# A change to a kernel

A Trainium2 kernel in raw Bass. Each change is traced through the code before it is run; then its result is given, and at the end why.

## The inputs

From the reference program:

~~~python
D_MODEL = 1024
BATCH = 1
SEQ = 256
DEPTH = 2
GRID_W = 64
CTX_LEN = 256
EPS = 1e-6
F32 = jnp.float32
SSD_HEADS = 8
SSD_HEAD_DIM = 64
SSD_INNER = SSD_HEADS * SSD_HEAD_DIM
SSD_GROUPS = 2
SSD_STATE = 128
SSD_CHUNK = 128
SSD_CONV = 3
SSD_GN = SSD_GROUPS * SSD_STATE
SSD_XB = SSD_INNER + SSD_GN
SSD_CONV_DIM = SSD_XB + SSD_GN
ATTN_HEADS = 8
ATTN_KV_HEADS = 2
ATTN_HEAD_DIM = 64
ATTN_Q_PER_KV = ATTN_HEADS // ATTN_KV_HEADS
ATTN_INNER = ATTN_HEADS * ATTN_HEAD_DIM
ATTN_KV_INNER = ATTN_KV_HEADS * ATTN_HEAD_DIM
ATTN_BLOCK = 128
ATTN_SCALE = ATTN_HEAD_DIM ** -0.5
ROPE_THETA = 10000.0
ROPE_AXIS_DIM = ATTN_HEAD_DIM // 2
HY_WIDTH = 512
HY_CONV = 3
HY_BANDS = 16
HY_EMB = 1 + 2 * HY_BANDS
HY_HIDDEN = 64
HY_FAST_DECAY_PCT = 0.3
HY_SLOW_DECAY_PCT = 1.5
HY_TARGET = 1e-2
D_MIX = SSD_INNER + ATTN_INNER + HY_WIDTH
D_FF = ((8 * D_MODEL // 3 + 255) // 256) * 256
N_MOD = 6
OFF_K = 0
OFF_V = OFF_K + ATTN_KV_INNER
OFF_XB = OFF_V + ATTN_KV_INNER
~~~

The reference program's inputs, by name, type and shape:

~~~text
x: float32 [1, 256, 1024]
c: float32 [1, 1024]
ctx: float32 [1, 256, 1024]
c_ctx: float32 [1024]
w_mod: float32 [2, 1024, 6144]
b_mod: float32 [2, 6144]
norm1_g: float32 [2, 1024]
w_in: float32 [2, 1024, 3856]
ssd_conv_w: float32 [2, 3, 1024]
ssd_conv_b: float32 [2, 1024]
ssd_a_log: float32 [2, 2, 8]
ssd_dt_bias: float32 [2, 2, 8]
ssd_d: float32 [2, 8]
ssd_norm_g: float32 [2, 512]
q_norm_g: float32 [2, 64]
k_norm_g: float32 [2, 64]
attn_norm_g: float32 [2, 512]
hy_conv_w: float32 [2, 3, 1536]
hy_conv_b: float32 [2, 1536]
hy_w1: float32 [2, 33, 64]
hy_b1: float32 [2, 64]
hy_freq: float32 [2, 64]
hy_w2: float32 [2, 64, 64]
hy_b2: float32 [2, 64]
hy_w3: float32 [2, 64, 1024]
hy_bias: float32 [2, 512]
hy_norm_g: float32 [2, 512]
w_out: float32 [2, 1536, 1024]
norm2_g: float32 [2, 1024]
w_gu: float32 [2, 1024, 5632]
w_down: float32 [2, 2816, 1024]
final_g: float32 [1024]
~~~

## The kernel

This version passes the check below. Parts that the changes do not touch are left out, as marked.

~~~python
import numpy as np
import concourse.bass as bass
from concourse import mybir
from contextlib import ExitStack
F32 = mybir.dt.float32
F32R = mybir.dt.float32r
ACT = mybir.ActivationFunctionType
ALU = mybir.AluOpType
AX_X = mybir.AxisListType.X
P = 128
D = 1024
L = 256
T = 2 * L
DEPTH = 2
KD = D // P
EPS = 1e-6
HEADS, HD = 8, 64
QKW = (HEADS + 2) * HD
GN = 256
NFREQ = 4
DFF = 2816
MODB = 6 * KD
CW = 256
OFF_K, OFF_XB, OFF_DT, OFF_C, OFF_Q, OFF_Z, OFF_HY = 0, 256, 1024, 1040, 1296, 1808, 2320
V_BMOD, V_N1, V_N2, V_SSDG, V_ATTG, V_HYG, V_SCB, V_HCB, V_FIN = 0, 48, 56, 64, 68, 72, 76, 84, 96
NA = 104
V_SCW, V_HCW, V_C, V_CC = NA, NA + 24, NA + 60, NA + 68
NB = 76
NV = NA + NB
W_IN = ([("xbc", OFF_XB + CW * i, i) for i in range(3)] + [("xbc", OFF_C, 3)]
# ... lines 31 to 33 left out
FFN = [(0, 6), (6, 5)]
STAGES = [("in", 15, 15), ("out", 8, 4), ("gu0", 12, 12), ("down0", 8, 4), ("gu1", 10, 10), ("down1", 8, 4)]
def plan():
    at, g, q = {}, 0, 0
    for l in range(DEPTH):
        for name, chunks, pairs in STAGES:
            at[l, name] = (g, q)
            g, q = g + chunks, q + pairs
    return at
PLAN = plan()
SMALL_LOADS = 48
CONV_CHUNKS = sum(kind in ("xbc", "hy") for kind, _, _ in W_IN)
CONV_BANK = (5, 6, 7, 0)
PV_BEFORE = (0, 8 * T // P)
def ffn_at(l, part):
    return l * sum(n for _, n in FFN) + sum(n for _, n in FFN[:part])
def constants():
# ... lines 51 to 76 left out
    row, col = np.repeat(np.arange(L // 64), 64).astype(f4), np.tile(np.arange(64), L // 64).astype(f4)
    ar, ac = (row[:, None] * freq).astype(np.float64), (col[:, None] * freq).astype(np.float64)
    rc = np.concatenate([np.cos(ar), np.cos(ar), np.cos(ac), np.cos(ac)], axis=1)
    rs = np.concatenate([-np.sin(ar), np.sin(ar), -np.sin(ac), np.sin(ac)], axis=1)
    rope = np.stack([rc, rs]).reshape(2, 2, P, 64).transpose(2, 0, 1, 3)
    return {"sq": sq, "fwd": fwd, "inv": inv, "feats": feats, "decay": decay, "rope": rope}
def backbone(nc, x, c, ctx_in, c_ctx, w_mod, b_mod, norm1_g, w_in, ssd_conv_w, ssd_conv_b, ssd_a_log,
# ... lines 84 to 86 left out
    with ExitStack() as stack:
        base = (nc.sbuf_base + 63) // 64 * 64
        KB = 1024
        def at(name, kb, shape, dt=F32):
            return nc.alloc_sbuf_tensor_at(name, [P] + shape, dt, offset=base + int(kb * KB))
        def sem(name):
            return stack.enter_context(nc.semaphore(name))
        xT = at("xT", 0, [KD, T])
        h_hi, h_lo = at("h_hi", 16, [KD, T], F32R), at("h_lo", 32, [KD, T], F32R)
        f_hi, f_lo = at("f_hi", 48, [12, T], F32R), at("f_lo", 72, [12, T], F32R)
        w_raw = at("w_raw", 96, [2, 8 * CW])
        w_hi, w_lo = at("w_hi", 112, [2, 8 * CW], F32R), at("w_lo", 128, [2, 8 * CW], F32R)
        m_raw = at("m_raw", 144, [2, 8 * CW])
        qk = at("qk", 160, [4, QKW])
        v_nat = at("v_nat", 170, [4, 2 * HD])
# ... lines 102 to 108 left out
        c_rope = at("c_rope", 197, [2, 2, HD])
        vecT = at("vecT", 198, [DEPTH, NV])
        modv = at("modv", 199.5, [DEPTH, MODB, 2])
        amod = at("amod", 200.25, [DEPTH, 2, KD, 2])
        qkg = at("qkg", 200.5, [DEPTH, 2, HD])
        wdt = at("wdt", 201.5, [8, 16])
        wdt_hi, wdt_lo = at("wdt_hi", 202, [8, 16], F32R), at("wdt_lo", 202.5, [8, 16], F32R)
        bc16 = at("bc16", 203, [DEPTH, 3, 16])
        cact = at("cact", 203.5, [KD, 2])
        hyc = at("hyc", 203.625, [4])
        (dtr, dab, dmx, dt, adt, cs, ncs, tot, wst, ecs, etot) = (
            at(n, 203.75 + 0.25 * i, [4, 16]) for i, n in enumerate(
                ("dtr", "dab", "dmx", "dt", "adt", "cs", "ncs", "tot", "wst", "ecs", "etot")))
        st4 = at("st4", 206.5, [4])
# ... lines 123 to 134 left out
        x_nat = at("x_nat", 16, [4, D])
        stag = at("stag", 32, [DEPTH, 2, P])
        y_nat = at("y_nat", 16, [2, D])
        y_fin = at("y_fin", 32, [KD, L])
# ... lines 139 to 160 left out
        ps = stack.enter_context(nc.psum_tensor("ps", [P, 8, 512], F32))
        MOD, STAT = 4, 5
        ident, ones, trif, trib = (c_sq[:, i, :] for i in range(4))
        w_full = [sem("w_full0"), sem("w_full1")]
        w_hi_done, w_split = sem("w_hi_done"), sem("w_split")
        w_used = sem("w_used")
        pair_free = [sem("pair_free0"), sem("pair_free1")]
        m_full = [sem("m_full0"), sem("m_full1")]
# ... lines 169 to 173 left out
        ffn_hi, ffn_lo = sem("ffn_hi"), sem("ffn_lo")
        reached = {e: sem(f"{e}_reached") for e in ("pe", "act", "dve")}
        S = {name: sem(name) for name in (
            "x_transposed", "xT_ready", "vec_transposed", "cact_ready",
# ... lines 178 to 188 left out
        class Program:
            def __init__(self, eng, me):
                self.eng, self.me = eng, me
                self.made, self.seen, self.points = {}, {}, 0
            def sig(self, ins, name):
                self.made[name] = self.made.get(name, 0) + 1
                ins.then_inc(S[name], 1)
            def after(self, name, k=1):
                self.seen[name] = self.seen.get(name, 0) + k
                self.eng.wait_ge(S[name], self.seen[name])
            def own(self, name):
                self.eng.wait_ge(S[name], self.made[name])
            def link(self, ins):
                self.sig(ins, f"{self.me}_link")
            def settle(self):
                self.own(f"{self.me}_link")
            def chain(self, ins):
                self.link(ins)
                self.settle()
            def barrier(self):
                self.points += 1
                self.eng.drain().then_inc(reached[self.me], 1)
                for e in ("pe", "act", "dve"):
                    if e != self.me:
                        self.eng.wait_ge(reached[e], self.points)
        def tokens(l):
            return T if l == 0 else L
        def tile_orders(d):
            return (2, 3, 0, 1) if d == 0 else (3, 2, 1, 0)
        def per_head(src, t, d):
            return src[:, t, 8 * d:8 * d + 8].unsqueeze(2).to_broadcast([P, 8, HD])
        def heads(ap):
            return ap.rearrange("p (h d) -> p h d", d=HD)
        block = stack.enter_context(nc.Block())
        @block.sync
        def _(sp):
            sp.dma_start(x_nat[:, 0:2, :], x[0].rearrange("(t p) d -> p t d", p=P)).then_inc(x_full, 16)
            sp.dma_start(x_nat[:, 2:4, :], ctx_in[0].rearrange("(t p) d -> p t d", p=P)).then_inc(x_full, 16)
            for dst, src in ((c_sq, k_sq), (c_fwd, k_fwd), (c_inv, k_inv), (c_rope, k_rope)):
                sp.dma_start(dst[:], src).then_inc(consts_full, 16)
            def load_mod(m, i=0):
                if m >= 2:
                    sp.wait_ge(mod_done, i * 2 + m - 1)
                src = w_mod[m // 24].rearrange("(k p) n -> p k n", p=P)
                sp.dma_start(m_raw[:, m % 2, :].rearrange("p (k n) -> p k n", n=CW),
                             src[:, :, bass.ds(i * (2 * CW) + (m % 24) * CW, CW)]).then_inc(m_full[m % 2], 16)
            def load_w(g, src, nk, step=0):
                if g >= 2:
                    sp.wait_ge(w_split, step + (g - 1))
                sp.dma_start(w_raw[:, g % 2, 0:nk * CW].rearrange("p (k n) -> p k n", n=CW), src)\
                    .then_inc(w_full[g % 2], 16)
            def load_small(l):
                for dst, src in ((t_w1[0:33, :], hy_w1[l]), (t_w2[0:64, :], hy_w2[l]), (t_w3[0:64, :], hy_w3[l]),
                                 (hyc[0:64, 0:1], hy_b1[l].rearrange("(p o) -> p o", o=1)),
                                 (hyc[0:64, 1:2], hy_freq[l].rearrange("(p o) -> p o", o=1)),
                                 (hyc[0:64, 2:3], hy_b2[l].rearrange("(p o) -> p o", o=1)),
                                 (t_hyb[0:1, :], hy_bias[l].rearrange("(o n) -> o n", o=1)),
                                 (t_feats[0:33, :], k_feats), (t_decay[:], k_decay)):
                    sp.dma_start(dst, src).then_inc(hyw_full, 16)
                sp.dma_start(wdt[:], w_in[l].rearrange("(k p) n -> p k n", p=P)[:, :, OFF_DT:OFF_DT + 16])\
                    .then_inc(wdt_full, 16)
            for l in range(DEPTH):
                if l == 1:
                    for e in ("pe", "act", "dve"):
                        sp.wait_ge(reached[e], 8)
                load_small(l)
                m = 0
                if l == 0:
                    for m in range(8):
                        load_mod(m)
                m = 8
                src = w_in[l].rearrange("(k p) n -> p k n", p=P)
                g = PLAN[l, "in"][0]
                for j, (kind, col, idx) in enumerate(W_IN):
                    load_w(g + j, src[:, :, col:col + CW], 8)
                    if l == 0:
                        load_mod(m + j)
                if l == 0:
                    load_mod(23)
                g = PLAN[l, "out"][0]
                src = w_out[l].rearrange("(k p) n -> p k n", p=P)
                with sp.Fori(0, 2) as i:
                    for j in range(4):
                        load_w(g + j, src[:, 6 * (j % 2):6 * (j % 2) + 6, bass.ds(i * (2 * CW) + (j // 2) * CW, CW)], 6, i * 4)
                if l == 0:
                    load_mod(24)
                    load_mod(25)
                m = 26
                for part, (c0, n) in enumerate(FFN):
                    g = PLAN[l, f"gu{part}"][0]
                    src = w_gu[l].rearrange("(k p) n -> p k n", p=P)
                    with sp.Fori(0, n) as i:
                        for j in range(2):
                            load_w(g + j, src[:, :, bass.ds(i * CW + (c0 * CW + j * DFF), CW)], 8, i * 2)
                            if l == 0:
                                load_mod(m + j, i)
                    m += 2 * n
                    g = PLAN[l, f"down{part}"][0]
                    src = w_down[l].rearrange("(k p) n -> p k n", p=P)
                    with sp.Fori(0, 2) as i:
                        for j in range(4):
                            k0 = 2 * c0 + n * (j % 2)
                            load_w(g + j, src[:, k0:k0 + n, bass.ds(i * (2 * CW) + (j // 2) * CW, CW)], n, i * 4)
            sp.wait_ge(S["y_nat_ready"], 1)
            sp.dma_start(out[0].rearrange("(t p) d -> p t d", p=P), y_nat[:]).then_inc(out_stored, 16)
            sp.wait_ge(out_stored, 16)
        @block.gpsimd
        def _(pool):
            def split(g, nk):
                pool.wait_ge(w_full[g % 2], 16 * (g // 2 + 1))
                if g >= 2:
                    pool.wait_ge(w_used, g - 1)
                n = nk * CW
                nc.gpsimd.tensor_copy(w_hi[:, g % 2, 0:n], w_raw[:, g % 2, 0:n]).then_inc(w_hi_done, 1)
                pool.wait_ge(w_hi_done, g + 1)
                nc.gpsimd.tensor_tensor(w_lo[:, g % 2, 0:n], w_raw[:, g % 2, 0:n],
                                        w_hi[:, g % 2, 0:n].bitcast(F32), ALU.subtract).then_inc(w_split, 1)
            for l in range(DEPTH):
                pool.wait_ge(wdt_full, 16 * (l + 1))
                nc.gpsimd.tensor_copy(wdt_hi[:], wdt[:]).then_inc(wdt_hi_done, 1)
                pool.wait_ge(wdt_hi_done, l + 1)
                nc.gpsimd.tensor_tensor(wdt_lo[:], wdt[:], wdt_hi[:].bitcast(F32), ALU.subtract).then_inc(wdt_split, 1)
                g = PLAN[l, "in"][0]
                for j in range(len(W_IN)):
                    split(g + j, 8)
                for stage, loops, body, nk in (("out", 2, 4, 6), ("gu0", 6, 2, 8), ("down0", 2, 4, 6),
                                               ("gu1", 5, 2, 8), ("down1", 2, 4, 5)):
                    g = PLAN[l, stage][0]
                    for j in range(loops * body):
                        split(g + j, nk)
        @block.tensor
        def _(pe):
            mm, transpose = nc.tensor.matmul, nc.tensor.transpose
            p = Program(pe, "pe")
            h_at = [0]
            def mod(m, i=0):
                o = (m // 24) * 2 * MODB + 4 * (m % 24)
                pe.wait_ge(m_full[m % 2], i * 16 + 16 * (m // 2 + 1))
                for j in range(2):
                    for k in range(KD):
                        last = mm(ps[:, MOD, bass.ds(i * 8 + (o + 2 * j), 2)],
                                  m_raw[:, m % 2, k * CW + j * P:k * CW + (j + 1) * P],
                                  cact[:, k, :], start=(k == 0), stop=(k == KD - 1))
                last.then_inc(mod_done, 1)
            def product(g, q, first, final, nk, k0, n, hi, lo, step=0, half=0, token_tiles=None):
                pe.wait_ge(w_split, step + (g + 1))
                if first and q >= 2:
                    pe.wait_ge(pair_free[q % 2], half + q // 2)
                b, s = 2 * (q % 2), g % 2
                if token_tiles is None:
                    for j in range(2):
                        o = ps[:, b + j, 0:n]
                        for k in range(nk):
                            w = slice(k * CW + j * P, k * CW + (j + 1) * P)
                            mm(o, w_hi[:, s, w], hi[:, k0 + k, 0:n], start=first and k == 0, stop=False)
                            mm(o, w_hi[:, s, w], lo[:, k0 + k, 0:n], start=False, stop=False)
                            last = mm(o, w_lo[:, s, w], hi[:, k0 + k, 0:n], start=False, stop=final and k == nk - 1)
                else:
                    for t in range(token_tiles):
                        o = ps[:, b + t // 2, (t % 2) * CW:(t % 2 + 1) * CW]
                        tok = slice(t * P, (t + 1) * P)
                        for k in range(nk):
                            w = slice(k * CW, (k + 1) * CW)
                            mm(o, hi[:, k, tok], w_hi[:, s, w], start=(k == 0), stop=False)
                            mm(o, hi[:, k, tok], w_lo[:, s, w], start=False, stop=False)
                            last = mm(o, lo[:, k, tok], w_hi[:, s, w], start=False, stop=(k == nk - 1))
                last.then_inc(w_used, 1)
            def project(l, stage, nk, n):
                g0, q0 = PLAN[l, stage]
                with pe.Fori(0, 2) as i:
                    for j in range(4):
                        product(g0 + j, q0 + j // 2, j % 2 == 0, j % 2 == 1, nk, nk * (j % 2), n, f_hi, f_lo,
                                step=i * 4, half=i)
            def stats(n):
                for k in range(KD):
                    p.after("squares")
                    p.sig(mm(ps[:, STAT, 0:n], ones, sqr[:, k % 2, 0:n], start=(k == 0), stop=(k == KD - 1)), "square_summed")
            def to_features(nat, tiles):
                for f in range(4):
                    for t in range(tiles):
                        last = transpose(ps[:, f, t * P:(t + 1) * P], nat[:, t, f * P:(f + 1) * P], ident)
                    p.sig(last, "feat_psum")
# ... lines 371 to 378 left out
            pe.wait_ge(small_full, 16 * SMALL_LOADS)
            for l in range(DEPTH):
                transpose(ps[:, 6, l * NV:l * NV + NA], stag[0:NA, l, 0, :], ident[0:NA, 0:NA])
                last = transpose(ps[:, 6, l * NV + NA:(l + 1) * NV], stag[0:NB, l, 1, :], ident[0:NB, 0:NB])
            p.sig(last, "vec_transposed")
            p.after("cact_ready")
            for l in range(DEPTH):
                n = tokens(l)
                tiles = n // P
# ... lines 388 to 398 left out
                p.after("taps_ready")
                for b, col, src in ((0, 0, t_sum), (1, P, t_sum), (2, 4 * P, t_diff), (3, 3 * P, t_diff), (6, 5 * P, t_sum)):
                    for t in range(2):
                        last = mm(ps[:, b, :], c_fwd[:, t, col:col + P], src[:, t, :], start=(t == 0), stop=(t == 1))
                p.sig(last, "spectra_psum")
                if l == 0:
# ... lines 405 to 417 left out
                p.sig(last, "dt_psum")
                g0, q0 = PLAN[l, "in"]
                for j, (kind, col, idx) in enumerate(W_IN):
                    wide = T if kind == "xbc" and idx < 3 else n
                    product(g0 + j, q0 + j, True, True, 8, 0, wide, h_hi, h_lo,
                            token_tiles={"z": tiles, "q": tiles, "kv": 4}.get(kind))
                    if l == 0:
                        mod(8 + j)
# ... lines 426 to 468 left out
                for d in range(2):
                    for s, t in enumerate(tile_orders(d)):
                        if s > 0:
                            p.after("state_ready")
# ... lines 473 to 493 left out
                units = [(t, u) for t in range(tiles) for u in range(8)]
                for i in range(len(units) + 2):
                    if i < len(units):
                        t, u = units[i]
                        j, b = u % 2, u // 2
                        k0, keys = (0, T) if t < 2 else (L, L)
                        row = slice(64 * j, 64 * j + 64)
                        p.sig(mm(ps[:, i % 2, 0:keys], qT[row, b, t * P:(t + 1) * P], kT[row, k0:k0 + keys],
                                 start=True, stop=True), "scores")
                    if 1 <= i <= len(units):
                        t, u = units[i - 1]
                        p.after("probs_ready")
                        for kk in range(4 if t < 2 else 2):
                            last = transpose(ps[:, 2 + (i - 1) % 2, kk * P:(kk + 1) * P], prob[:, (i - 1) % 2, kk * P:(kk + 1) * P], ident)
                        p.sig(last, "probT_psum")
                    if i >= 2:
                        t, u = units[i - 2]
                        if u == 0 and t >= 2:
                            p.after("o_ready")
                        j, b = u % 2, u // 2
                        p.after("probT_ready")
                        nk, v0 = (4, 0) if t < 2 else (2, 2)
                        o = ps[:, 6 + t % 2, (b + 4 * j) * HD:(b + 4 * j + 1) * HD]
                        for kk in range(nk):
                            last = mm(o, probT[:, i % 2, kk * P:(kk + 1) * P], v_nat[:, v0 + kk, j * HD:(j + 1) * HD],
                                      start=(kk == 0), stop=(kk == nk - 1))
                        p.sig(last, "pv_done")
                p.after("o_ready", min(tiles, 2))
# ... lines 522 to 552 left out
                m = 26
                for part, (c0, cnt) in enumerate(FFN):
                    g0, q0 = PLAN[l, f"gu{part}"]
                    with pe.Fori(0, cnt) as i:
                        for j in range(2):
                            product(g0 + j, q0 + j, True, True, 8, 0, n, h_hi, h_lo, step=i * 2, half=i)
                            if l == 0:
                                mod(m + j, i)
                    m += 2 * cnt
                    pe.wait_ge(ffn_lo, ffn_at(l, part) + cnt)
                    project(l, f"down{part}", cnt, n)
                p.barrier()
            stats(L)
# ... lines 566 to 571 left out
        def _(act):
            A = nc.scalar.activation
            p = Program(act, "act")
            loads = []
            for l in range(DEPTH):
                for row, v, cnt in ((V_BMOD, b_mod[l], 48), (V_N1, norm1_g[l], 8), (V_N2, norm2_g[l], 8),
                                    (V_SSDG, ssd_norm_g[l], 4), (V_ATTG, attn_norm_g[l], 4), (V_HYG, hy_norm_g[l], 4),
# ... lines 579 to 585 left out
                    loads.append((stag[row - NA:row - NA + 8, l, 1, :], v.rearrange("(j p) -> j p", p=P)))
                for dst, v, cnt in ((bc16[:, l, 0, 0:8], ssd_dt_bias[l, 0], 8), (bc16[:, l, 0, 8:16], ssd_dt_bias[l, 1], 8),
                                    (bc16[:, l, 1, 0:8], ssd_a_log[l, 0], 8), (bc16[:, l, 1, 8:16], ssd_a_log[l, 1], 8),
                                    (bc16[:, l, 2, 0:8], ssd_d[l], 8), (qkg[:, l, 0, :], q_norm_g[l], HD),
                                    (qkg[:, l, 1, :], k_norm_g[l], HD)):
                    loads.append((dst, v.rearrange("(o h) -> o h", o=1).to_broadcast([P, cnt])))
            assert len(loads) == SMALL_LOADS, len(loads)
            for dst, src in loads:
                act.dma_start(dst, src).then_inc(small_full, 16)
            def norm(n, src):
                for k in range(KD):
                    if k >= 2:
                        p.after("square_summed")
                    p.sig(A(sqr[:, k % 2, 0:n], src[:, k, 0:n], ACT.Square), "squares")
                p.after("square_summed", 2)
                p.chain(A(lnt[:, 0:n], ps[:, STAT, 0:n], ACT.Ln, scale=1.0 / D, bias=eps1[:, 0:1]))
                p.sig(A(rstd[:, 0:n], lnt[:, 0:n], ACT.Exp, scale=-0.5), "rstd_ready")
            def round_h(n):
                for k in range(KD):
                    p.after("hm_ready")
                    p.sig(A(h_hi[:, k, 0:n], hm[:, k % 2, 0:n], ACT.Copy), "h_hi_ready")
            def round_features(l, blk0, gcol, n):
                for f in range(4):
                    p.after("feat_psum")
                    p.sig(A(f_hi[:, blk0 + f, 0:n], ps[:, f, 0:n], ACT.Identity, scale=vecT[:, l, gcol + f:gcol + f + 1]), "f_hi_ready")
            def token_rms(nat, scratch, tiles, name):
                for t in range(tiles):
                    p.chain(A(scratch, nat[:, t, :], ACT.Square, accum_out=st4[:, t:t + 1]))
                p.chain(A(st4[:, 0:tiles], st4[:, 0:tiles], ACT.Ln, scale=1.0 / 512, bias=eps1[:, 0:1]))
                p.sig(A(st4[:, 0:tiles], st4[:, 0:tiles], ACT.Exp, scale=-0.5), name)
            for k in range(KD):
                p.after("x_transposed")
                p.sig(A(xT[:, k, :], ps[:, k % 4, :], ACT.Copy), "xT_ready")
            p.after("vec_transposed")
            p.link(A(vecT[:].rearrange("p l v -> p (l v)"), ps[:, 6, 0:DEPTH * NV], ACT.Copy))
            act.wait_ge(small_full, 16 * SMALL_LOADS)
            for l in range(DEPTH):
                p.link(A(bc16[:, l, 1, :], bc16[:, l, 1, :], ACT.Exp))
            p.settle()
            A(cact[:, :, 0], vecT[:, 0, V_C:V_C + 8], ACT.Silu)
            p.sig(A(cact[:, :, 1], vecT[:, 0, V_CC:V_CC + 8], ACT.Silu), "cact_ready")
            for l in range(DEPTH):
                n = tokens(l)
                tiles = n // P
                p.barrier()
                for i in range(2):
                    p.after("arg_ready")
                    p.sig(A(t_h[0:64, i, :], t_arg[0:64, :], ACT.Sin), "sine_ready")
                p.barrier()
                norm(T, xT)
                round_h(T)
                g0, q0 = PLAN[l, "in"]
                waiting = None
                for j, (kind, col, idx) in enumerate(W_IN):
                    g, q = g0 + j, q0 + j
                    b = 2 * (q % 2)
                    if kind in ("xbc", "hy"):
                        act.wait_ge(w_used, g + 1)
                        for jj in range(2):
                            blk = 2 * idx + jj
                            if kind == "xbc":
                                wide = T if idx < 3 else n
                                dst, wc, bc = xbc[:, blk, 0:wide], V_SCW + 8 + blk, V_SCB + blk
                            else:
                                wide = n
                                dst = (hyv, x1, x0)[blk // 4][:, blk % 4, 0:n]
                                wc, bc = V_HCW + 12 + blk, V_HCB + blk
                            A(dst, ps[:, b + jj, 0:wide], ACT.Identity, scale=vecT[:, l, wc:wc + 1],
                              bias=vecT[:, l, bc:bc + 1]).then_inc(conv_init, 1)
                    if waiting is not None:
                        wq, wi, ww = waiting
                        act.wait_ge(pair_free[wq % 2], wq // 2 + 1)
                        p.link(A(xbc[:, 2 * wi:2 * wi + 2, 0:ww], xbc[:, 2 * wi:2 * wi + 2, 0:ww], ACT.Silu))
                    waiting = (q, idx, T if idx < 3 else n) if kind == "xbc" else None
                    if kind == "z":
                        act.wait_ge(w_used, g + 1)
                        for bb in range(tiles // 2):
                            last = A(zs[:, 2 * bb:2 * bb + 2, idx * CW:(idx + 1) * CW],
                                     ps[:, b + bb, :].rearrange("p (t n) -> p t n", t=2), ACT.Silu)
                        last.then_inc(pair_free[q % 2], 1)
                p.barrier()
                p.after("dt_abs")
                p.chain(A(dmx[:], dab[:], ACT.Exp, scale=-1.0))
                p.sig(A(dt[:], dmx[:], ACT.Ln, bias=1.0), "softplus_tail")
                for t in range(4):
                    p.after("xs_transposed")
                    p.sig(A(xsn[:, t, :], ps[:, t, :], ACT.Copy), "xsn_ready")
                p.after("decays_arg")
                A(wst[:], wst[:], ACT.Exp)
                A(ecs[:], cs[:], ACT.Exp)
                A(etot[:], tot[:], ACT.Exp)
                p.after("g_cst_psum")
                A(gT[:, :, 0:tiles, :], ps[:, 0:2, 0:n].rearrange("p g (t s) -> p g t s", s=P), ACT.Copy)
                p.sig(A(csT[0:16, 0:n], ps[0:16, 5, 0:n], ACT.Copy), "g_cst_ready")
                for h in range(HEADS):
                    p.after("diff_ready")
# ... lines 682 to 689 left out
                for t in range(4):
                    p.after("heads_transposed")
                    if t < tiles:
                        A(qT[:, :, t * P:(t + 1) * P], ps[:, t % 2, :].rearrange("p (b n) -> p b n", b=4), ACT.Copy)
                    p.sig(A(kT[:, t * P:(t + 1) * P], ps[:, 2 + t % 2, 0:P], ACT.Copy), "qkT_ready")
                for i in range(8 * tiles):
                    t, u = i // 8, i % 8
                    keys = T if t < 2 else L
                    c8 = (t % 2) * 8 + u
                    p.after("row_max")
                    if i >= 2:
                        p.after("probT_psum")
                    if u == 0 and t >= 2:
                        p.after("o_ready")
                    p.sig(A(prob[:, i % 2, 0:keys], ps[:, i % 2, 0:keys], ACT.Exp, bias=sm[:, 0, c8:c8 + 1],
                            accum_out=sm[:, 1, c8:c8 + 1]), "probs_ready")
                p.after("probT_psum", 2)
                p.after("o_ready", min(tiles, 2))
                token_rms(onat, prob[:, 0, :], tiles, "o_rms")
                round_features(l, 4, V_ATTG, n)
                p.barrier()
                for t in range(tiles):
                    p.after("vx_transposed")
                    p.sig(A(vn[:, t, :], ps[:, t, :], ACT.Copy), "vn_ready")
                p.after("yhy_part", n // L)
                for k in range(4):
                    if k:
                        p.after("hy_summed")
                    p.sig(A(hsq[:, 0:n], yhy[:, k, 0:n], ACT.Square), "hy_sq")
                p.after("hy_summed")
                p.chain(A(hsq[:, 0:n], ps[:, STAT, 0:n], ACT.Ln, scale=1.0 / 512, bias=eps1[:, 0:1]))
                p.sig(A(hrs[:, 0:n], hsq[:, 0:n], ACT.Exp, scale=-0.5), "hy_rms")
                for k in range(4):
                    p.after("yhy_normed")
                    p.sig(A(f_hi[:, 8 + k, 0:n], yhy[:, k, 0:n], ACT.Identity, scale=vecT[:, l, V_HYG + k:V_HYG + k + 1]), "f_hi_ready")
                p.barrier()
                p.barrier()
                norm(n, xT)
                round_h(n)
                for part, (c0, cnt) in enumerate(FFN):
                    g0, q0 = PLAN[l, f"gu{part}"]
                    bg = 2 * (q0 % 2)
                    with act.Fori(0, cnt) as i:
                        act.wait_ge(w_used, i * 2 + (g0 + 1))
                        A(gate[:, :, 0:n], ps[:, bg:bg + 2, 0:n], ACT.Silu).then_inc(pair_free[q0 % 2], 1)
                        act.wait_ge(pair_free[(q0 + 1) % 2], i + ((q0 + 1) // 2 + 1))
                        A(f_hi[:, bass.ds(i * 2, 2), 0:n], hidden[:, :, 0:n], ACT.Copy).then_inc(ffn_hi, 1)
                p.barrier()
            norm(L, xT)
        @block.vector
        def _(dve):
            V = nc.vector
            TT, TS, STT = V.tensor_tensor, V.tensor_scalar, V.scalar_tensor_tensor
            p = Program(dve, "dve")
            def modulated(l, which, n):
                p.after("rstd_ready")
                def rest(k):
                    p.after("h_hi_ready")
                    p.sig(TT(h_lo[:, k, 0:n], hm[:, k % 2, 0:n], h_hi[:, k, 0:n].bitcast(F32), ALU.subtract), "h_ready")
                for k in range(KD):
                    if k >= 2:
                        rest(k - 2)
                        p.own("h_ready")
                    p.chain(TT(hf[:, k % 2, 0:n], xT[:, k, 0:n], rstd[:, 0:n], ALU.mult))
                    for s in range(n // L):
                        ins = TS(hm[:, k % 2, s * L:(s + 1) * L], hf[:, k % 2, s * L:(s + 1) * L],
                                 amod[:, l, which, k, s:s + 1], modv[:, l, 24 * which + k, s:s + 1], ALU.mult, ALU.add)
                    p.sig(ins, "hm_ready")
                rest(KD - 2)
                rest(KD - 1)
            def split_features(l, blk0, gcol, n):
                for f in range(4):
                    p.after("feat_psum")
                    p.after("f_hi_ready")
                    STT(out=f_lo[:, blk0 + f, 0:n], in0=ps[:, f, 0:n], scalar=vecT[:, l, gcol + f:gcol + f + 1],
                        in1=f_hi[:, blk0 + f, 0:n].bitcast(F32), op0=ALU.mult, op1=ALU.subtract)
            def read_mod(l, b0, b1):
                o = l * 2 * MODB
                src = ps[:, MOD, o:o + 2 * MODB].rearrange("p (b s) -> p b s", s=2)
                for s in range(2):
                    p.link(TT(modv[:, l, b0:b1, s], src[:, b0:b1, s], vecT[:, l, V_BMOD + b0:V_BMOD + b1], ALU.add))
                p.settle()
            def scale_mod(l, which):
                for s in range(2):
                    p.link(STT(out=amod[:, l, which, :, s], in0=modv[:, l, 24 * which + 8:24 * which + 16, s], scalar=1.0,
                               in1=vecT[:, l, V_N1 + 8 * which:V_N1 + 8 * which + 8], op0=ALU.add, op1=ALU.mult))
                p.settle()
            def residual(l, stage, gate_blk, n):
                g0, q0 = PLAN[l, stage]
                with dve.Fori(0, 2) as i:
                    for pr in range(2):
                        q = q0 + pr
                        b = 2 * (q % 2)
                        dve.wait_ge(w_used, i * 4 + (g0 + 2 * pr + 2))
                        for jj in range(2):
                            blk = 2 * pr + jj
# ... lines 786 to 792 left out
            p.after("cact_ready")
            for l in range(DEPTH):
                p.link(TS(bc16[:, l, 1, :], bc16[:, l, 1, :], -1.0, None, ALU.mult))
                p.link(TS(qkg[:, l, 0, :], qkg[:, l, 0, :], HD ** -0.5, None, ALU.mult))
            p.settle()
            for l in range(DEPTH):
                n = tokens(l)
                tiles = n // P
                p.barrier()
                for i in range(2):
                    p.after("filt_psum")
                    p.chain(TS(t_arg[0:64, :], ps[0:64, 6 + i, 0:L], hyc[0:64, 2 * i:2 * i + 1], hyc[0:64, 1:2], ALU.add, ALU.mult))
                    p.chain(TS(t_k[0:64, :], t_arg[0:64, :], 0.15915494309189535, 12582912.0, ALU.mult, ALU.add))
                    p.chain(TS(t_k[0:64, :], t_k[0:64, :], 12582912.0, None, ALU.subtract))
                    for part in (6.28125, 1.9350051879882812e-03, 3.0199159819567e-07):
                        p.chain(STT(out=t_arg[0:64, :], in0=t_k[0:64, :], scalar=-part, in1=t_arg[0:64, :], op0=ALU.mult, op1=ALU.add))
                    p.sig(TS(t_arg[0:64, :], t_arg[0:64, :], 3.1415925, -3.1415925, ALU.min, ALU.max), "arg_ready")
                p.after("filt_psum")
# ... lines 811 to 815 left out
                p.link(TT(t_sum[:], t_filt[:, :, 0:512], t_filt[:, :, 512:1024], ALU.add))
                p.link(TT(t_diff[:], t_filt[:, :, 0:512], t_filt[:, :, 512:1024], ALU.subtract))
                p.settle()
                p.sig(TT(t_sum[0:1, 0, :], t_sum[0:1, 0, :], t_hyb[0:1, :], ALU.add), "taps_ready")
# ... lines 820 to 822 left out
                if l == 0:
                    dve.wait_ge(mod_done, 8)
                    read_mod(0, 0, 16)
                else:
                    dve.wait_ge(mod_done, 48)
                    read_mod(1, 0, MODB)
# ... lines 829 to 832 left out
                p.link(TT(dtr[:], ps[:, 6, 0:64].rearrange("p (t i) -> p t i", i=16),
                          bc16[:, l, 0:1, :].to_broadcast([P, 4, 16]), ALU.add))
                g0, q0 = PLAN[l, "in"]
                blocks = l * 2 * CONV_CHUNKS
                for j, (kind, col, idx) in enumerate(W_IN):
                    g, q = g0 + j, q0 + j
                    b = 2 * (q % 2)
                    if kind in ("xbc", "hy"):
                        wide = T if kind == "xbc" and idx < 3 else n
                        cols = []
                        for jj in range(2):
                            blk = 2 * idx + jj
                            dst = xbc[:, blk, 0:wide] if kind == "xbc" else (hyv, x1, x0)[blk // 4][:, blk % 4, 0:n]
                            w0, w2 = (V_SCW + blk, V_SCW + 16 + blk) if kind == "xbc" else (V_HCW + blk, V_HCW + 24 + blk)
                            cols.append((dst.rearrange("p (s t) -> p s t", t=L),
                                         ps[:, b + jj, 0:wide].rearrange("p (s t) -> p s t", t=L), w0, w2))
# ... lines 849 to 857 left out
                        ins.then_inc(pair_free[q % 2], 1)
                        if kind == "hy" and 2 <= idx < 4:
                            dve.wait_ge(pair_free[q % 2], q // 2 + 1)
                            s = slice(2 * (idx - 2), 2 * (idx - 2) + 2)
                            TT(hyv[:, s, 0:n], hyv[:, s, 0:n], x1[:, s, 0:n], ALU.mult)
                    elif kind in ("kv", "q"):
                        dve.wait_ge(w_used, g + 1)
                        for bb in range(2 if kind == "kv" else tiles // 2):
                            src = ps[:, b + bb, :].rearrange("p (t n) -> p t n", t=2)
                            tt = slice(2 * bb, 2 * bb + 2)
                            if kind == "kv":
                                V.tensor_copy(v_nat[:, tt, :], src[:, :, 128:256])
                                ins = V.tensor_copy(qk[:, tt, 512:QKW], src[:, :, 0:128])
                            else:
                                ins = V.tensor_copy(qk[:, tt, idx * CW:(idx + 1) * CW], src)
                        ins.then_inc(pair_free[q % 2], 1)
                if l == 0:
# ... lines 875 to 888 left out
                p.link(TS(ncs[:], cs[:], -1.0, None, ALU.mult))
                p.sig(TT(wst[:], tot[:], cs[:], ALU.subtract), "decays_arg")
                p.after("xs_transposed", 4)
                V.tensor_copy(bnat[:, 0:2, :], ps[:, 5, :].rearrange("p (t n) -> p t n", t=2))
# ... lines 893 to 924 left out
                for d in range(2):
                    for s, t in enumerate(tile_orders(d)):
                        if s > 0 and t < tiles:
                            p.after("yoff_psum")
                            p.chain(TT(heads(xw[:]), heads(ps[:, 6, :]), per_head(ecs, t, d), ALU.mult))
# ... lines 930 to 1060 left out
                for part, (c0, cnt) in enumerate(FFN):
# ... lines 1062 to 1064 left out
                    with dve.Fori(0, cnt) as i:
                        dve.wait_ge(pair_free[q0 % 2], i + (q0 // 2 + 1))
                        dve.wait_ge(w_used, i * 2 + (g0 + 2))
                        TT(hidden[:, :, 0:n], gate[:, :, 0:n], ps[:, bu:bu + 2, 0:n], ALU.mult).then_inc(pair_free[(q0 + 1) % 2], 1)
                        dve.wait_ge(pair_free[(q0 + 1) % 2], i + ((q0 + 1) // 2 + 1))
                        dve.wait_ge(ffn_hi, i + (f0 + 1))
                        TT(f_lo[:, bass.ds(i * 2, 2), 0:n], hidden[:, :, 0:n],
                           f_hi[:, bass.ds(i * 2, 2), 0:n].bitcast(F32), ALU.subtract).then_inc(ffn_lo, 1)
                        dve.wait_ge(ffn_lo, i + (f0 + 1))
                    residual(l, f"down{part}", 40, n)
# ... lines 1075 to 1084 left out
_INS = ["x", "c", "ctx", "c_ctx", "w_mod", "b_mod", "norm1_g", "w_in", "ssd_conv_w", "ssd_conv_b", "ssd_a_log",
# ... lines 1086 to 1088 left out
_CONSTS = ["sq", "fwd", "inv", "feats", "decay", "rope"]
def kernel(**inputs):
# ... lines 1091 to 1095 left out
    for name, a in [(n, inputs[n]) for n in _INS] + [(f"const_{n}", tables[n].astype(np.float32)) for n in _CONSTS]:
        a = np.ascontiguousarray(a)
        arrays[f"in_{name}_dram"] = a
        args.append(nc.dram_tensor(f"in_{name}_dram", a.shape, mybir.dt.from_np(a.dtype), kind="ExternalInput").ap())
    args.append(nc.dram_tensor("out_0_dram", (1, L, D), F32, kind="ExternalOutput").ap())
# ... lines 1101 to 1104 left out
~~~

## The check

Each version is built for the chip and then run in the instruction-level simulator with its race detector on. The run must end, and the outputs must be finite and agree with the reference within bounds. A version can fail by a data race, a semaphore race, a deadlock, NaN or inf, wrong values, a read of memory that it has not written, or a refusal by the build. The simulator fills memory that was never written with NaN and refuses most reads of bytes that still belong to an earlier tile.

## Change 1, to the kernel above

~~~diff
--- before.py
+++ after.py
@@ -247,8 +247,12 @@
                     sp.dma_start(dst, src).then_inc(hyw_full, 16)
                 sp.dma_start(wdt[:], w_in[l].rearrange("(k p) n -> p k n", p=P)[:, :, OFF_DT:OFF_DT + 16])\
                     .then_inc(wdt_full, 16)
+            def load_in(l, j):
+                load_w(PLAN[l, "in"][0] + j, w_in[l].rearrange("(k p) n -> p k n", p=P)[:, :, W_IN[j][1]:W_IN[j][1] + CW], 8)
             for l in range(DEPTH):
                 if l == 1:
+                    load_in(1, 0)
+                    load_in(1, 1)
                     for e in ("pe", "act", "dve"):
                         sp.wait_ge(reached[e], 8)
                 load_small(l)
@@ -257,10 +261,9 @@
                     for m in range(8):
                         load_mod(m)
                 m = 8
-                src = w_in[l].rearrange("(k p) n -> p k n", p=P)
-                g = PLAN[l, "in"][0]
-                for j, (kind, col, idx) in enumerate(W_IN):
-                    load_w(g + j, src[:, :, col:col + CW], 8)
+                for j in range(len(W_IN)):
+                    if l == 0 or j >= 2:
+                        load_in(l, j)
                     if l == 0:
                         load_mod(m + j)
                 if l == 0:
@@ -294,15 +297,13 @@
             sp.wait_ge(out_stored, 16)
         @block.gpsimd
         def _(pool):
-            def split(g, nk):
-                pool.wait_ge(w_full[g % 2], 16 * (g // 2 + 1))
-                if g >= 2:
-                    pool.wait_ge(w_used, g - 1)
-                n = nk * CW
-                nc.gpsimd.tensor_copy(w_hi[:, g % 2, 0:n], w_raw[:, g % 2, 0:n]).then_inc(w_hi_done, 1)
-                pool.wait_ge(w_hi_done, g + 1)
-                nc.gpsimd.tensor_tensor(w_lo[:, g % 2, 0:n], w_raw[:, g % 2, 0:n],
-                                        w_hi[:, g % 2, 0:n].bitcast(F32), ALU.subtract).then_inc(w_split, 1)
+            def split(g, nk, step=0):
+                h = nk // 2
+                for part, (a, b) in enumerate(((0, h * CW), (h * CW, nk * CW))):
+                    pool.wait_ge(w_hi_done, step * 2 + (2 * g + part + 1))
+                    last = nc.gpsimd.tensor_tensor(w_lo[:, g % 2, a:b], w_raw[:, g % 2, a:b],
+                                                   w_hi[:, g % 2, a:b].bitcast(F32), ALU.subtract)
+                last.then_inc(w_split, 1)
             for l in range(DEPTH):
                 pool.wait_ge(wdt_full, 16 * (l + 1))
                 nc.gpsimd.tensor_copy(wdt_hi[:], wdt[:]).then_inc(wdt_hi_done, 1)
@@ -314,8 +315,9 @@
                 for stage, loops, body, nk in (("out", 2, 4, 6), ("gu0", 6, 2, 8), ("down0", 2, 4, 6),
                                                ("gu1", 5, 2, 8), ("down1", 2, 4, 5)):
                     g = PLAN[l, stage][0]
-                    for j in range(loops * body):
-                        split(g + j, nk)
+                    with pool.Fori(0, loops) as i:
+                        for j in range(body):
+                            split(g + j, nk, i * body)
         @block.tensor
         def _(pe):
             mm, transpose = nc.tensor.matmul, nc.tensor.transpose
@@ -613,6 +615,12 @@
                     p.chain(A(scratch, nat[:, t, :], ACT.Square, accum_out=st4[:, t:t + 1]))
                 p.chain(A(st4[:, 0:tiles], st4[:, 0:tiles], ACT.Ln, scale=1.0 / 512, bias=eps1[:, 0:1]))
                 p.sig(A(st4[:, 0:tiles], st4[:, 0:tiles], ACT.Exp, scale=-0.5), name)
+            def round_w(g, step=0, half=0):
+                act.wait_ge(w_full[g % 2], half * 16 + 16 * (g // 2 + 1))
+                if g >= 2:
+                    act.wait_ge(w_used, step + (g - 1))
+                for a in (0, 4 * CW):
+                    A(w_hi[:, g % 2, a:a + 4 * CW], w_raw[:, g % 2, a:a + 4 * CW], ACT.Copy).then_inc(w_hi_done, 1)
             for k in range(KD):
                 p.after("x_transposed")
                 p.sig(A(xT[:, k, :], ps[:, k % 4, :], ACT.Copy), "xT_ready")
@@ -632,6 +640,8 @@
                     p.after("arg_ready")
                     p.sig(A(t_h[0:64, i, :], t_arg[0:64, :], ACT.Sin), "sine_ready")
                 p.barrier()
+                if l == 0:
+                    round_w(0)
                 norm(T, xT)
                 round_h(T)
                 g0, q0 = PLAN[l, "in"]
@@ -639,6 +649,7 @@
                 for j, (kind, col, idx) in enumerate(W_IN):
                     g, q = g0 + j, q0 + j
                     b = 2 * (q % 2)
+                    round_w(g + 1)
                     if kind in ("xbc", "hy"):
                         act.wait_ge(w_used, g + 1)
                         for jj in range(2):
@@ -723,6 +734,16 @@
                     p.after("yhy_normed")
                     p.sig(A(f_hi[:, 8 + k, 0:n], yhy[:, k, 0:n], ACT.Identity, scale=vecT[:, l, V_HYG + k:V_HYG + k + 1]), "f_hi_ready")
                 p.barrier()
+                def round_stage(stage):
+                    g0 = PLAN[l, stage][0]
+                    last = l == DEPTH - 1 and stage == "down1"
+                    with act.Fori(0, 1 if last else 2) as i:
+                        for j in range(4):
+                            round_w(g0 + j + 1, i * 4, i * 2)
+                    if last:
+                        for j in range(4, 7):
+                            round_w(g0 + j + 1)
+                round_stage("out")
                 p.barrier()
                 norm(n, xT)
                 round_h(n)
@@ -730,10 +751,13 @@
                     g0, q0 = PLAN[l, f"gu{part}"]
                     bg = 2 * (q0 % 2)
                     with act.Fori(0, cnt) as i:
+                        round_w(g0 + 1, i * 2, i)
                         act.wait_ge(w_used, i * 2 + (g0 + 1))
                         A(gate[:, :, 0:n], ps[:, bg:bg + 2, 0:n], ACT.Silu).then_inc(pair_free[q0 % 2], 1)
+                        round_w(g0 + 2, i * 2, i)
                         act.wait_ge(pair_free[(q0 + 1) % 2], i + ((q0 + 1) // 2 + 1))
                         A(f_hi[:, bass.ds(i * 2, 2), 0:n], hidden[:, :, 0:n], ACT.Copy).then_inc(ffn_hi, 1)
+                    round_stage(f"down{part}")
                 p.barrier()
             norm(L, xT)
         @block.vector
~~~

### Trace

1. Hunks, in order.
 - sync: new `load_in(l, j)`. At `l == 1`, chunks `j` = 0 and 1 are loaded before the `reached` waits of 8. The loop skips them later. Touches `w_raw`, `w_full`, `w_split`.
 - gpsimd `split`: loses `w_full`, `w_used` and the copy into `w_hi`. It subtracts in two parts behind `w_hi_done`, with one `w_split`.
 - gpsimd stages after "in": Python loops become `pool.Fori`.
 - scalar: `round_w` copies `w_raw` to `w_hi` in two 4*CW halves, each incrementing `w_hi_done`.
 - scalar calls: `round_w(0)` before `norm` at l = 0, `round_w(g + 1)` in the "in" loop, `round_stage` for "out" and each "down", and two calls per gu trip.

2. Chunk numbers from `STAGES`. Layer 0: in 0-14, out 15-22, gu0 23-34, down0 35-42, gu1 43-52, down1 53-60. Layer 1 adds 61: in 61-75, out 76-83, gu0 84-95, down0 96-103, gu1 104-113, down1 114-121.

3. Is each chunk rounded once, in order?
 - Layer 0: `round_w(0)`, then the in loop gives 1..15. "out" with g0 = 15 gives 16-19 at i = 0 and 20-23 at i = 1. gu0 gives 24+2i and 25+2i, so 24..35 by i = 5. down0 gives 36..43, gu1 44..53, down1 54..61.
 - Layer 1: no `round_w(0)`, since 61 is done. In gives 62..76, out 77..84, gu0 85..96, down0 97..104, gu1 105..114. The last down1 runs `Fori(0, 1)` for 115..118, then `range(4, 7)` for 119..121.
 - All 122 appear once, with none beyond the last.

4. Wait values in `round_w`. `w_full[g % 2]` must reach `half * 16 + 16 * (g // 2 + 1)`.
 - Chunk 20 is g = 16 at i = 1: half = 2, so 32 + 144 = 176. Directly, 16*(20//2+1) = 176.
 - Chunk 35 is g = 25, i = 5: 80 + 208 = 288, and 16*18 = 288.
 - `w_used` for chunk 35 is 10 + 24 = 34, so product 33, the last user of that slot, is finished.

5. Pool counts. Scalar adds 2 per chunk. Pool waits `step * 2 + (2 * g + part + 1)`. For chunk 19 (g = 15, i = 1, body 4) that is 8+31 = 39 and 40, which equal 2*19+1 and 2*19+2. Halves: for nk = 8 both cut at 4*CW. For nk = 6 the first part ends at 3*CW, and for nk = 5 at 2*CW; both lie inside the first scalar half. The second part waits for both halves.

6. The pool lost `w_full` and `w_used`. Can `w_lo` be overwritten under a matmul? `pool.wait_ge(w_hi_done, ...)` is met only by scalar copies issued after `act.wait_ge(w_used, step + (g - 1))`, which also covers product g-2's reads of `w_lo`. The same chain carries the DMA arrival. Product g-2 had itself waited on `w_split` of g-2, so the pool's reads of the old `w_hi` are over too.

7. `w_split` now rides only on the second subtract. Does it cover the first? The Trainium skill's GPSIMD page says each core begins instruction N+1 after its own share of N, and completion needs all eight cores with their writes drained. Thus completion of the second includes the first. The two write different columns and neither reads the other's result, so that page's warning about cross-core reads does not bite.

8. Scalar always rounds 8*CW, even for chunks of 6 or 5 blocks. Are the tail bytes written? Slots 0 and 1 were filled whole by the nk = 8 chunks 0..14. The tail holds an older chunk's finite numbers, whose `w_full` was waited for. The next overwrite, `load_w(g + 2)`, waits for `w_split` of g, behind both scalar halves. The matmuls use only `nk` blocks, so stale tails never enter a product.

9. Deadlock at the start: `round_w(0)` needs chunk 0, behind `load_mod(7)`, which waits `mod_done` 6. PE's mod calls there are partly left out, but the printed `if l == 0:` stands directly after `spectra_psum`, and mod needs only `m_full` and `cact`. Were `stats` ahead of them, scalar would block it; the printed placement points to mod first. That hidden body is the one small uncertainty.

10. In loop, trip j: `round_w(g + 1)` waits for product g-1, before chunk g's bank is emptied. Product g-1 needs chunk g-1 rounded (trip j-2) and pair q-3 freed (trip j-3 on scalar, with vector work needing only its `conv_init`). Sync needs `mod_done` 7+j before load j+1, that is mod(6+j), after product j-2. Trip 14: chunk 15 sits behind `load_mod(23)`, needing 22 mods; mod(21) follows product 13. No cycle.

11. "out": scalar now stays between two formerly adjacent barriers. Chunk 17 needs product 15. Is PE's "out" in that window, its lines being partly left out? After the second barrier `norm(n, xT)` reads `xT` with no other wait, so the residual addition, and hence "out", must precede that barrier. Chunk 23 needs product 21 and a load behind `load_mod(25)`, which wants 24 mods. Mod(23) is loaded before "out". This closes, subject to PE's unseen mod(23) position, which vector's modulation reads bound.

12. gu0 trip i: round 24+2i (needs product 22+2i), gate SiLU after product 23+2i, whose chunk was rounded one step earlier, then round 25+2i (needs product 23+2i, just waited for). Vector's `w_used` of 25+2i needs product 24+2i, whose chunk is already rounded. Sync's loads need mods 24+2i and 25+2i, both from before this trip. At i = 5, chunk 35 is loaded by down0's first `load_w` after `w_split` 34. The loop turns freely; gu1 does likewise with odd g0 = 43.

13. Layer crossing: scalar rounds 61 before its eighth barrier. Under the old order sync would load it only after `reached` 8; the diff moves `load_in(1, 0)` ahead. Chunk 61 waits `w_split` 60 and chunk 62 waits 61, both layer 0 splits. The pool's split of 61 waits for `wdt`, loaded after the barrier, but only `load_in(1, 2)` needs `w_split` 62, and it comes after `load_small(1)`. `w_raw` was already in continuous use by prefetch, so early loading takes no new space.

14. Operands: scalar reads SBUF F32 and writes F32R with `ACT.Copy`, as `h_hi` is made; the subtract uses that very `w_hi`, so hi plus lo still rebuilds the weight. Local names `g0` and `last` inside `round_stage` do not leak. Nested `i * 2 * 16` is ordinary register arithmetic.

15. Forecast: every count matches and no cycle appears. The riskiest new access is scalar's pre-barrier round of chunk 61, closed by `load_in(1, 0)` standing before the `reached` waits. The residual risk is a hang in a left-out PE line.

Verdict before the run: it passes the check (chance of passing: 88 in 100).

### Result

The version passed the check.

## Why change 1 passed

A near version deadlocked:

~~~text
DeadlockException: Deadlock detected!
simulate(): machine quiescent with 17 timeline(s) still parked — deadlock:
  core 0 I-4299: parked on SemWait { wait: SyncWait { sync_type: semaphore, id: 122, ant_name: Some("act_reached"), wait_mode: sem_ge_imm, wait_value: Some(8), wait_reg: None }, receive_overhead_ns: 12 }
  core 0 I-452: parked on SemWait { wait: SyncWait { sync_type: semaphore, id: 122, ant_name: Some("act_reached"), wait_mode: sem_ge_imm, wait_value: Some(8), wait_reg: None }, receive_overhead_ns: 0 }
[cut]
~~~

From that version to this one:

~~~diff
--- before.py
+++ after.py
@@ -248,6 +248,10 @@
                 sp.dma_start(wdt[:], w_in[l].rearrange("(k p) n -> p k n", p=P)[:, :, OFF_DT:OFF_DT + 16])\
                     .then_inc(wdt_full, 16)
+            def load_in(l, j):
+                load_w(PLAN[l, "in"][0] + j, w_in[l].rearrange("(k p) n -> p k n", p=P)[:, :, W_IN[j][1]:W_IN[j][1] + CW], 8)
             for l in range(DEPTH):
                 if l == 1:
+                    load_in(1, 0)
+                    load_in(1, 1)
                     for e in ("pe", "act", "dve"):
                         sp.wait_ge(reached[e], 8)
@@ -258,8 +262,7 @@
                         load_mod(m)
                 m = 8
-                src = w_in[l].rearrange("(k p) n -> p k n", p=P)
-                g = PLAN[l, "in"][0]
-                for j, (kind, col, idx) in enumerate(W_IN):
-                    load_w(g + j, src[:, :, col:col + CW], 8)
+                for j in range(len(W_IN)):
+                    if l == 0 or j >= 2:
+                        load_in(l, j)
                     if l == 0:
                         load_mod(m + j)
~~~

The easiest place to break is the layer crossing. In layer 0, `round_stage("down1")` has g0 = 53, so its last call is `round_w(61)`, before scalar's final barrier of that layer. It waits for `w_full[1]` at 16*(61//2+1) = 496, which only the load of chunk 61 can complete. Sync does not pass `sp.wait_ge(reached[e], 8)` until scalar has drained at that barrier.

`load_in(1, 0)` placed before those waits breaks the cycle. Its own wait is `w_split` 60, met by the splits of chunks 0 to 59. `load_in(1, 1)` waits for 61, again layer 0 splits. The pool's split of 61 may stand behind `wdt_full`; the first load that needs it is `load_in(1, 2)`, with `w_split` 62, after `load_small(1)`.

The near version loaded chunk 61 in the later loop, behind the `reached` waits. Its message shows two waits parked on `act_reached` at 8: scalar never made that increment. The shown part does not print scalar's own parked wait; that it is `w_full1` at 496 is likely, from the code. The rule is plain in the code: a wait cannot be met by a load that is issued only after the waiting engine has moved on.

On a chip. No chip run of this version is shown, and a pass in the simulator leaves that open.

The trace in hindsight. Step 13 decided it: it found scalar's rounding of 61 ahead of `reached` 8 and the load moved ahead of that wait. Its counts, 60, 61 and 62, recount correctly. Its "only `load_in(1, 2)` needs `w_split` 62" is too strong: the tensor engine's product of chunk 61 also waits for 62 in `pe.wait_ge(w_split, step + (g + 1))`. That product belongs to layer 1, after the barrier, so it adds no cycle.

Step 10 is false in "vector work needing only its `conv_init`": for "kv" and "q" chunks vector waits `dve.wait_ge(w_used, g + 1)` and scalar frees no pair. This adds no cycle, because that product is already older.

Steps 9 and 11 rested on left-out PE lines, for the place of the first mods, of "out" and of mod(23). The pass settles that these orders do not hang in the simulator.

To carry over. When an engine starts to work one chunk ahead, follow its last call in each layer across the barrier, and check that the load it waits for is issued before any wait on that engine's own barrier signal.
